# A change to a kernel

A Trainium2 kernel in raw Bass. Each change is traced through the code before it is run; then its result is given, and at the end why.

## The inputs

From the reference program:

~~~python
D_MODEL = 4096
BATCH = 1
SEQ = 256
DEPTH = 1
CHUNK = 64
WINDOW = 128
WIN_CHUNKS = WINDOW // CHUNK
ATTN_HEAD_DIM = 128
ATTN_Q_HEADS = D_MODEL // 256
ATTN_KV_HEADS = ATTN_Q_HEADS // 4
ATTN_WIDTH = ATTN_Q_HEADS * ATTN_HEAD_DIM
KV_WIDTH = ATTN_KV_HEADS * ATTN_HEAD_DIM
HGRN_HEADS = D_MODEL // 256
HGRN_EXPAND = 128
HGRN_HEAD_V = 128
HGRN_WIDTH = HGRN_HEADS * HGRN_EXPAND
HGRN_V_WIDTH = HGRN_HEADS * HGRN_HEAD_V
SPLITS = (ATTN_WIDTH, KV_WIDTH, KV_WIDTH, ATTN_WIDTH,
          HGRN_WIDTH, HGRN_WIDTH, HGRN_V_WIDTH, HGRN_V_WIDTH,
          D_MODEL, D_MODEL)
N_IN = int(sum(SPLITS))
SPLIT_POINTS = tuple(int(p) for p in np.cumsum(SPLITS)[:-1])
EPS = 1e-6
kernel_name = "hybrid_swa_sink_hgrn2_gated_merge"
_drawn_inputs = setup_inputs
def setup_inputs(seed: int = 0) -> dict:
    key = jax.random.key(seed)
    ks = jax.random.split(key, 10)
    f32 = jnp.float32
    x = jax.random.normal(ks[0], (BATCH, SEQ, D_MODEL), f32)
    norm_gain = 1.0 + 0.02 * jax.random.normal(ks[1], (DEPTH, D_MODEL), f32)
    w_in = jax.random.normal(ks[2], (DEPTH, D_MODEL, N_IN), f32) * D_MODEL ** -0.5
    attn_sinks = 0.5 * jax.random.normal(ks[3], (DEPTH, ATTN_Q_HEADS), f32)
    lb_logits = jax.random.normal(ks[4], (DEPTH + 1, HGRN_WIDTH), f32)
    hgrn_norm_gain = 1.0 + 0.02 * jax.random.normal(ks[5], (DEPTH, HGRN_V_WIDTH), f32)
    w_up_attn = jax.random.normal(ks[6], (DEPTH, ATTN_WIDTH, D_MODEL), f32) * ATTN_WIDTH ** -0.5
    w_up_hgrn = jax.random.normal(ks[7], (DEPTH, HGRN_V_WIDTH, D_MODEL), f32) * HGRN_V_WIDTH ** -0.5
    w_out = jax.random.normal(ks[8], (DEPTH, D_MODEL, D_MODEL), f32) * D_MODEL ** -0.5
    final_norm_gain = 1.0 + 0.02 * jax.random.normal(ks[9], (D_MODEL,), f32)
    return {"x": x, "norm_gain": norm_gain, "w_in": w_in, "attn_sinks": attn_sinks,
            "lb_logits": lb_logits, "hgrn_norm_gain": hgrn_norm_gain,
            "w_up_attn": w_up_attn, "w_up_hgrn": w_up_hgrn, "w_out": w_out,
            "final_norm_gain": final_norm_gain}
def setup_inputs(seed=0):
    import zlib
    import numpy as np
    out = dict(_drawn_inputs(seed))
    spreads = {}
    factors = {'norm_gain': 5.871, 'attn_sinks': 8.0, 'hgrn_norm_gain': 8.0, 'final_norm_gain': 2.81}
    for name, (base, spread) in spreads.items():
        noise = np.random.default_rng([zlib.crc32(name.encode()), seed]).standard_normal(out[name].shape)
        drawn = base * np.exp(spread * noise) if base else spread * noise
        out[name] = __import__('jax').numpy.asarray(drawn.astype(out[name].dtype))
    for name, factor in factors.items():
        out[name] = (out[name] * factor).astype(out[name].dtype)
    return out
~~~

## The kernel

This version passes the check below. Parts that the changes do not touch are left out, as marked.

~~~python
from contextlib import ExitStack
import concourse.bass as bass
from concourse import mybir
P = 128
F32 = mybir.dt.float32
F32R = mybir.dt.float32r
ALU = mybir.AluOpType
ACT = mybir.ActivationFunctionType
AX = mybir.AxisListType
AX_X = AX.X
SEQ = 256
TT = SEQ // P
D = 4096
KT = D // P
HD = 128
HEADS = 16
KVH = 4
GH = 4
GROUPS = HEADS // GH
CHUNK = 64
CHUNKS = SEQ // CHUNK
BLK = GH * HD
WID = HEADS * HD
UT = WID // P
NB = D // BLK
# ... lines 26 to 42 left out
T_AM = T_DIAG + P
T_SCAN = T_AM + P + SEEN
T_ID = T_SCAN + SEQ
# ... lines 46 to 53 left out
N_HG = GROUPS * 4 * KT
N_KV = N_HG + 2 * KT
N_AT = N_KV + GROUPS * 2 * KT
# ... lines 57 to 62 stand in the diff
        if isinstance(it, int):
            return (base + per * it + k) // unit
        assert per % unit == 0
        return it * (per // unit) + (base + k) // unit
    return c
def build(nc, x, norm_gain, w_in, attn_sinks, lb_logits, hgrn_norm_gain, w_up_attn, w_up_hgrn,
          w_out, final_norm_gain, tables, out):
    ctx = ExitStack()
    with ctx:
        def sb(name, shape, dt=F32):
            return ctx.enter_context(nc.sbuf_tensor(name, shape, dt))
        def sem(name):
            return ctx.enter_context(nc.semaphore(name))
# ... lines 76 to 84 left out
        k_att = sb("k_att", [P, GH, SEQ])
        v_att = sb("v_att", [P, TT, BLK])
# ... lines 87 to 95 left out
        def at(base, name, shape, dt=F32):
            n = 4
            for s in shape[1:]:
                n *= s
            return nc.alloc_sbuf_tensor_at(name, shape, dt, offset=base), base + n
        a_hi, b1 = at(region_base, "a_hi", [P, UT, SEQ], F32R)
        a_lo, b2 = at(b1, "a_lo", [P, UT, SEQ], F32R)
        b_hi, b3 = at(b2, "b_hi", [P, UT, SEQ], F32R)
        b_lo, _ = at(b3, "b_lo", [P, UT, SEQ], F32R)
        decay, q = at(region_base, "decay", [P, L_X + 1, SEQ])
        lev_m, q = at(q, "lev_m", [P, NL + 1, P])
        at_m, q = at(q, "at_m", [P, TT, P])
        fg, q = at(q, "fg", [P, SEQ])
        kf, q = at(q, "kf", [P, SEQ])
        gl, q = at(q, "gl", [P, SEQ])
        qn, q = at(q, "qn", [P, TT, NEAR])
        cross, q = at(q, "cross", [P, P])
        osq, q = at(q, "osq", [P, TT, HD])
        msq, q = at(q, "msq", [P, 8])
# ... lines 115 to 120 stand in the diff
        lbw, q = at(q, "lbw", [P, 80])
        xr, q = at(region_base, "xr", [P, TT, D])
        fgain, q = at(q, "fgain", [P, D])
        sq_o, q = at(q, "sq_o", [P, BLK])
        proj, _ = at(proj_base, "proj", [P, NB, GH * SEQ])
        sq_x, q = at(proj_base, "sq_x", [P, SQ])
        sq_v, q = at(q, "sq_v", [P, SQ])
        q = proj_base + 4 * 4 * GH * SEQ
        s_sb, q = at(q, "s_sb", [P, P + SEQ])
        p_t, q = at(q, "p_t", [P, 3, P])
        qw, q = at(q, "qw", [P, SEQ])
        aa, q = at(q, "aa", [P, TT, HD])
        mx, q = at(q, "mx", [P, 8])
        negm, q = at(q, "negm", [P, 8])
        rowsum, q = at(q, "rowsum", [P, 8])
        esink, q = at(q, "esink", [P, 8])
        den, q = at(q, "den", [P, 8])
        rden, q = at(q, "rden", [P, 8])
        turn_a, q = at(q, "turn_a", [P, TT, BLK])
        assert q <= proj_base + 4 * NB * GH * SEQ
        sig_b = k_att[:, :, :].rearrange("p h t -> p (h t)").rearrange("p (t n) -> p t n", t=TT)
        y_row = v_att
        acc = ctx.enter_context(nc.psum_tensor("acc", [P, 2, 2 * BLK], F32))
        lev = ctx.enter_context(nc.psum_tensor("lev", [P, 2 * 512], F32))
        mis = ctx.enter_context(nc.psum_tensor("mis", [P, 512], F32))
        outp = ctx.enter_context(nc.psum_tensor("outp", [P, 512], F32))
        w_landed = [sem(f"w_landed{i}") for i in range(RING)]
        hi_ready = sem("hi_ready")
        lo_ready = sem("lo_ready")
        pe_done = sem("pe_done")
        tile0_done = sem("tile0_done")
        ident_in, tab_in, vec_in, sink_in = sem("ident_in"), sem("tab_in"), sem("vec_in"), sem("sink_in")
        x_landed = [sem(f"x_landed{i}") for i in range(len(X_CUTS) - 1)]
        eps_set = sem("eps_set")
        xsq, xsq_v = sem("xsq"), sem("xsq_v")
        xs_sum, xs_root, xs_rs = sem("xs_sum"), sem("xs_root"), sem("xs_rs")
# ... lines 157 to 165 stand in the diff
        ends_used, masked, att_done = sem("ends_used"), sem("masked"), sem("att_done")
        ho_done, osq_done, root_done, rs_done = sem("ho_done"), sem("osq_done"), sem("root_done"), sem("rs_done")
        bb_done, bb_tr, b_hi_done, b_lo_done = sem("bb_done"), sem("bb_tr"), sem("b_hi_done"), sem("b_lo_done")
        qw_done, score_done, s_masked, mx_done, negm_done = sem("qw_done"), sem("score_done"), sem("s_masked"), sem("mx_done"), sem("negm_done")
        unseen_zero = sem("unseen_zero")
# ... lines 171 to 177 stand in the diff
        fs_sum, fs_root, fs_rs, stored = sem("fs_sum"), sem("fs_root"), sem("fs_rs"), sem("stored")
        fin_0, fin_1 = sem("fin_0"), sem("fin_1")
        ident = tab[:, T_ID:T_ID + P]
# ... lines 181 to 187 left out
        def level_scores(t, i):
# ... lines 189 to 191 left out
            elif i in INNER:
                o = lev[:, t * 512 + (i - 1) * half:t * 512 + i * half]
# ... lines 194 to 198 left out
        def near_scores(t):
            return lev[:, (t + 1) * 512 - NEAR:(t + 1) * 512]
        spots = [lev[:, 0:512], lev[:, 512:1024], mis[:, :], outp[:, :]]
        def heads(slot):
            return proj[:, bass.ds(slot, 1), :].rearrange("p one (h t) -> p (one h) t", h=GH)
        def flat(slot):
            return proj[:, bass.ds(slot, 1), :].rearrange("p one n -> p (one n)")
        def rows(slot):
# ... lines 207 to 212 stand in the diff
        @block.sync
        def _(sp):
# ... lines 215 to 219 left out
            def load_steps(n, w, col, steps, first=0):
                with sp.Fori(0, steps // (2 * RING)) as c:
                    for r in range(RING):
                        sp.wait_ge(lo_ready, c * (2 * RING) + n(2 * r - 2 * RING + 2))
                        sp.dma_start(raw[:, r, :, :], w[:, bass.ds(c * (2 * RING) + (first + 2 * r), 2), bass.ds(col, BLK)]
# ... lines 225 to 252 left out
            def load_tail(n, par):
                cols = bass.ds(n * BLK, BLK)
                sp.dma_start(xr[:, :, cols], x_rows[:, :, cols]).then_inc(xr_in[par], 16)
                sp.dma_start(fgain[:, cols], fgain_rows[:, cols]).then_inc(xr_in[par], 16)
# ... lines 257 to 273 left out
        def _(pe):
            def step_r(n, k, par, l_hi, l_lo, kt, last, free, rows_done=None):
# ... lines 276 to 278 left out
                outs = [(acc[:, par, t * BLK:(t + 1) * BLK], slice(t * P, (t + 1) * P)) for t in range(TT)]
# ... lines 280 to 284 left out
                for t, (o, tok) in enumerate(outs):
                    m = nc.tensor.matmul(o, l_hi[:, kt, tok], w_lo[:, s, :], start=False, stop=last)
# ... lines 287 to 299 stand in the diff
                    nc.tensor.matmul(level_scores(t, i), decay[:, i - 1, tok], late_half(decay[:, i - 1, tok], i),
                                     start=True, stop=True)
                nc.tensor.matmul(near_scores(t), kf[:, tok], qn[:, t, :], start=True, stop=True).then_inc(levels_done, 1)
            def hgrn_side(k, hd, slot, b, groups):
                if k == 8:
                    pe.wait_ge(dec_mul, hd(1))
                    nc.tensor.matmul(outp[:, SEQ:SEQ + P], decay[:, L_X, 0:P], decay[:, L_X, P:SEQ],
                                     start=True, stop=True).then_inc(cross_done, 1)
                    for t in range(TT):
                        nc.tensor.matmul(level_scores(t, 0), decay[:, L_END, t * P:(t + 1) * P],
                                         late_half(decay[:, L_G, t * P:(t + 1) * P], 0), start=True, stop=True)
                    levels(0)
                if k == 10:
                    levels(1)
                if k == 20:
                    pe.wait_ge(i_copied, groups)
                    pe.wait_ge(cross_copied, hd(1))
                    pe.wait_ge(att_done, hd(0) * 2 + 2)
                    iv = rows(slot + 2)[:, :, b * HD:(b + 1) * HD]
                    nc.tensor.matmul(outp[:, 0:P], at_m[:, 0, :], iv[:, 0, :], start=True, stop=True)
                    nc.tensor.matmul(outp[:, P:SEQ], at_m[:, 1, :], iv[:, 1, :], start=True, stop=False)
                    m = nc.tensor.matmul(outp[:, P:SEQ], cross[:, :], iv[:, 0, :], start=False, stop=True)
                    m.then_inc(ho_done, 1)
                if k == 28:
                    pe.wait_ge(bb_done, hd(1))
                    for t in range(TT):
                        m = nc.tensor.transpose(mis[:, t * P:(t + 1) * P], bb[:, t, :], ident)
                    m.then_inc(bb_tr, 1)
            def attn_scores(k, hd, g):
                if k == 13:
                    pe.wait_ge(qw_done, hd(1))
                    keys = k_att[:, bass.ds(g, 1), :].rearrange("p one t -> p (one t)")
                    nc.tensor.matmul(lev[:, 0:P], qw[:, 0:P], keys[:, 0:P], start=True, stop=True)
                    nc.tensor.matmul(lev[:, P:P + SEEN], qw[:, P:SEQ], keys[:, SEQ - SEEN:], start=True, stop=True).then_inc(score_done, 1)
            def attn_side(k, hd, g):
                if k == 5:
                    pe.wait_ge(unseen_zero, 1)
                    pe.wait_ge(p_exp, hd(1))
                    for i in range(3):
                        m = nc.tensor.transpose(mis[:, i * P:(i + 1) * P], s_sb[:, i * P:(i + 1) * P], ident)
# ... lines 340 to 346 stand in the diff
                    nc.tensor.matmul(outp[:, P:SEQ], p_t[:, 2, :], vh[:, 1, :], start=False, stop=True).then_inc(pv_done, 1)
                if k == 11:
                    pe.wait_ge(aa_done, hd(1))
                    for t in range(TT):
                        m = nc.tensor.transpose(lev[:, 512 + t * P:512 + (t + 1) * P], aa[:, t, :], ident)
                    m.then_inc(aa_tr, 1)
            pe.wait_ge(vec_in, 48)
            pe.wait_ge(ident_in, 16)
            nc.tensor.transpose(outp[:, 0:80], vrow[0:80, :], ident[0:80, 0:80]).then_inc(vec_tr, 1)
            def input_pair(p):
# ... lines 357 to 361 left out
                for i in range(2):
                    for t in range(TT):
                        kt = 2 * p + i
# ... lines 365 to 372 stand in the diff
                        kk = b * KT + k
# ... lines 374 to 428 stand in the diff
                            attn_scores(k % 16, lambda i, u=k // 16: (GROUPS - 1) * GH + u + 1 + i, GROUPS - 1)
                if side:
# ... lines 431 to 437 left out
            with hinted(pe, NB) as j:
                merge(count(N_AT, N_GATE, j), j, False)
            def project(n, before, first):
                for b in range(2):
                    for k in range(KT):
# ... lines 443 to 450 stand in the diff
        @block.scalar
        def _(act):
            def round_step(n, k, fresh=False):
# ... lines 454 to 457 left out
                nc.scalar.activation(w_hi[:, k % RING, :], raw[:, (k // 2) % RING, k % 2, :], ACT.Copy).then_inc(hi_ready, 1)
            def scaled(rows_sb, par, func):
                for t in range(TT):
                    m = nc.scalar.activation(rows_sb[:, t, :], acc[:, par, t * BLK:(t + 1) * BLK], func, scale=small[:, 8 + t:9 + t])
                return m
            def stage(rows_sb, par, n_end, func):
                act.wait_ge(pe_done, n_end)
                scaled(rows_sb, par, func).then_inc(staged, 1)
            def hgrn_epilogue(b, par, n_end, slot):
                if b == 2:
                    act.wait_ge(pe_done, n_end)
                    scaled(rows(slot + 2), par, ACT.Copy).then_inc(i_copied, 1)
                elif b == 3:
                    act.wait_ge(pe_done, n_end)
# ... lines 472 to 481 stand in the diff
                    nc.scalar.activation(gl[:, :], fg[:, :], ACT.Ln).then_inc(ln_done, 1)
                if k in (28, 30):
# ... lines 484 to 486 left out
            def hgrn_side(k, hd, groups, slot, b):
                if k == 13:
                    act.wait_ge(cross_done, hd(1))
                    nc.scalar.activation(cross[:, :], outp[:, SEQ:SEQ + P], ACT.Copy).then_inc(cross_copied, 1)
                if k == 24:
                    act.wait_ge(ho_done, hd(1))
                    for t in range(TT):
                        m = nc.scalar.activation(osq[:, t, :], outp[:, t * P:(t + 1) * P], ACT.Square, scale=SCALE,
                                                 accum_out=msq[:, t:t + 1])
                    m.then_inc(osq_done, 1)
                    act.wait_ge(osq_done, hd(1))
                    nc.scalar.activation(rs[:, 0:TT], msq[:, 0:TT], ACT.Sqrt, bias=eps_t[:, :]).then_inc(root_done, 1)
                if k == 31:
                    act.wait_ge(bb_tr, hd(1))
                    nc.scalar.activation(b_hi[:, bass.ds(hd(0), 1), :].rearrange("p one t -> p (one t)"), mis[:, 0:SEQ], ACT.Copy,
                                         scale=vec[:, bass.ds(hd(64), 1)]).then_inc(b_hi_done, 1)
            def attn_side(k, hd):
                if k == 5:
                    act.wait_ge(negm_done, hd(1))
                    cuts = (slice(0, P), slice(P + SEQ - SEEN, P + SEQ))
                    for t in range(TT):
                        nc.scalar.activation(s_sb[:, cuts[t]], s_sb[:, cuts[t]], ACT.Exp, bias=negm[:, t:t + 1],
                                             accum_out=rowsum[:, t:t + 1])
                    nc.scalar.activation(esink[:, 0:TT], negm[:, 0:TT], ACT.Exp, bias=sink[:, bass.ds(hd(0), 1)]).then_inc(p_exp, 1)
                if k == 9:
                    act.wait_ge(p_tr, hd(1))
                    nc.scalar.activation(p_t[:, :, :], mis[:, 0:3 * P].rearrange("p (i t) -> p i t", i=3), ACT.Copy).then_inc(pt_copied, 1)
                if k == 15:
                    act.wait_ge(aa_tr, hd(1))
                    nc.scalar.activation(a_hi[:, bass.ds(hd(0), 1), :].rearrange("p one t -> p (one t)"), lev[:, 512:512 + SEQ], ACT.Copy
                                         ).then_inc(a_hi_done, 1)
            def attn_load(k, g, qslot, b):
                if k == 12:
                    nc.scalar.activation(qw[:, :], heads(qslot)[:, b, :], ACT.Copy, scale=SCALE).then_inc(qw_done, 1)
# ... lines 521 to 532 left out
            def input_pair(p):
                act.wait_ge(x_tr, p + 1)
                for i in range(2):
                    kt = 2 * p + i
                    m = nc.scalar.activation(h_hi[:, kt, :], spots[p % 4][:, i * SEQ:(i + 1) * SEQ], ACT.Copy, scale=vec[:, kt:kt + 1])
                m.then_inc(h_hi_done, 1)
# ... lines 539 to 545 stand in the diff
                        if first and b == 0 and k % 2 == 0 and k // 2 + 1 < KT // 2:
                            input_pair(k // 2 + 1)
                        if first and b == 0:
                            if k + 2 < KT:
                                round_step(n, k + 2, fresh=True)
                            if k in SQ_AT:
                                x_squares(SQ_AT.index(k))
                            if k == KT - 2:
                                act.wait_ge(xs_sum, TT)
                                nc.scalar.activation(small[:, 6:8], small[:, 4:6], ACT.Sqrt, scale=1.0 / D, bias=eps_t[:, :]
                                                     ).then_inc(xs_root, 1)
                        else:
                            round_step(n, kk)
                        if first and b == 1 and k == 4:
                            act.wait_ge(sink_in, 16)
# ... lines 561 to 602 stand in the diff
                    elif k >= 16:
# ... lines 604 to 625 stand in the diff
                        else:
# ... lines 627 to 639 stand in the diff
                        if k < 48:
                            attn_load(k % 16, GROUPS - 1, ((GROUPS - 1) % 2) * 2, k // 16 + 1)
                        if k == 7:
                            act.wait_ge(pe_done, n(0))
                            scaled(rows(((GROUPS - 1) % 2) * 2 + 1), 1, ACT.Silu).then_inc(silu_done, 1)
                        attn_side(k % 16, lambda i: h0 + i)
                    if k == KT + 8:
                        act.wait_ge(pe_done, n(KT))
                        scaled(rows(j), 0, ACT.Sigmoid).then_inc(sig_a_done, 1)
                    if k == 2 * KT + 3:
                        act.wait_ge(pe_done, n(2 * KT))
                        scaled(sig_b, 1, ACT.Sigmoid).then_inc(sig_b_done, 1)
            merge(count(N_AT), 0, True)
            with hinted(act, NB) as j:
                merge(count(N_AT, N_GATE, j), j, False)
            def project(n, first, a):
                for b in range(2):
# ... lines 657 to 667 stand in the diff
                for t in range(TT):
                    act.wait_ge(res_done, i * 2 + (t + 1))
# ... lines 670 to 674 left out
            with hinted(act, NB // 2) as m:
                project(count(N_MERGE, 2 * KT, m), False, count(0, 2, m))
            nc.scalar.activation(small[:, 6:7], eps_t[:, :], ACT.Sqrt)
            squares(NB - 1)
# ... lines 679 to 681 left out
            act.wait_ge(gained, NB - 1)
            for i in range(len(FINAL) - 2):
                cols = slice(FINAL[i], FINAL[i + 1])
                nc.scalar.activation(xr[:, 1, cols], xr[:, 1, cols], ACT.Copy, scale=small[:, 5:6]).then_inc(fin_1, 1)
        @block.vector
        def _(dve):
            def rest_step(n, k):
# ... lines 689 to 697 stand in the diff
                    dve.wait_ge(fg_done, hd(1))
                    nc.vector.tensor_scalar(kf[:, :], fg[:, :], -1.0, 1.0, ALU.mult, ALU.add).then_inc(kf_done, 1)
# ... lines 700 to 719 left out
            def hgrn_side(k, hd, z_count, slot, b):
                if k in range(1, 8):
                    qh = heads(slot + 1)[:, b, :]
                    if k in (1, 5):
# ... lines 724 to 730 stand in the diff
                        kv = kf[:, :].rearrange("p (c two m) -> p c two m", two=2, m=m)
                        qv = qh.rearrange("p (c two m) -> p c two m", two=2, m=m)
# ... lines 733 to 766 left out
                if k == 27:
                    dve.wait_ge(rs_done, hd(1))
                    dve.wait_ge(silu_done, z_count)
# ... lines 770 to 778 left out
            def attn_side(k, hd, z_count, zslot, b):
# ... lines 780 to 797 left out
                if k == 12:
                    dve.wait_ge(rden_done, hd(1))
                    dve.wait_ge(pv_done, hd(1))
                    dve.wait_ge(silu_done, z_count)
# ... lines 802 to 848 left out
                    nc.vector.tensor_scalar(oml[:, :], lb[:, :], -1.0, 1.0, ALU.mult, ALU.add).then_inc(lb_ready, 1)
# ... lines 850 to 855 stand in the diff
                            if k + 2 < KT:
# ... lines 857 to 869 left out
                        if not side and b == 1:
                            lower_bound(k)
# ... lines 872 to 879 stand in the diff
                            hgrn_ahead(k, lambda i, b=b: hd(b + 1 + i), g, prev_slot, b + 1)
            hgrn_group(count(0), count(-GH, GH, 0), 0, 0, 4, False)
            with hinted(dve, GROUPS) as g:
                hgrn_group(count(0, 4 * KT, g), count(-GH, GH, g), g, (g % 2) * 4, ((g + 1) % 2) * 4, True)
            last_set = ((GROUPS - 1) % 2) * 4
# ... lines 885 to 892 stand in the diff
            with hinted(dve, GROUPS) as g:
                n = count(N_KV, 2 * KT, g)
                hd = count(-GH, GH, g)
# ... lines 896 to 911 stand in the diff
                        nc.vector.tensor_tensor(flat(j), flat(j), acc[:, 0, :], ALU.mult).then_inc(ya_done, 1)
            def add_b(j, n_end):
# ... lines 914 to 916 left out
                nc.vector.tensor_tensor(sb_flat, sb_flat, acc[:, 1, :], ALU.mult).then_inc(yb_part, 1)
# ... lines 918 to 923 stand in the diff
            def residual(i, par, n_end):
                cols = bass.ds(i * BLK, BLK)
                for t in range(TT):
# ... lines 927 to 930 left out
                    nc.vector.tensor_tensor(xr[:, t, cols], xr[:, t, cols], acc[:, par, t * BLK:(t + 1) * BLK], ALU.add
# ... lines 932 to 937 left out
            def project(n, first, a):
                for b in range(2):
                    for k in range(KT):
                        if first and b == 0 and k in Y_AT:
                            j = Y_AT.index(k)
# ... lines 943 to 951 stand in the diff
                                residual(a(b - 1), (b - 1) % 2, n(b * KT))
# ... lines 953 to 955 left out
            with hinted(dve, NB // 2) as m:
                project(count(N_MERGE, 2 * KT, m), False, count(0, 2, m))
            dve.wait_ge(xr_in[1], (NB // 2) * 32)
            residual(NB - 1, 1, N_MERGE + NB * KT)
            dve.wait_ge(rsq_done, 2 * NB)
# ... lines 961 to 963 left out
            dve.wait_ge(gained, NB - 1)
# ... lines 965 to 976 left out
def constant_tables(np):
# ... lines 978 to 984 left out
    for tile in range(TT):
        first = T_AM + tile * P
# ... lines 987 to 1011 left out
~~~

## The check

Each version is built for the chip and then run in the instruction-level simulator with its race detector on. The run must end, and the outputs must be finite and agree with the reference within bounds. A version can fail by a data race, a semaphore race, a deadlock, NaN or inf, wrong values, a read of memory that it has not written, or a refusal by the build. The simulator fills memory that was never written with NaN and refuses most reads of bytes that still belong to an earlier tile.

## Change 1, to the kernel above

~~~diff
--- before.py
+++ after.py
@@ -57,6 +57,15 @@
 N_GATE = 2 * KT + 2 * UT
 N_MERGE = N_AT + NB * N_GATE
 LEVEL_ARGS = [22, 23, 24, 25, 26]
+SUB = 32
+SUBS = P // SUB
+HG_TURN = {20: [0], 29: [1], 30: [2, 3], 0: [4], 8: [5, 6], 9: [7, 8], 10: [9, 10], 11: [11, 12], 12: [13, 14], 14: [15]}
+QA_FIRST = {14: [0], 16: [1], 18: [2, 3], 20: [4, 5], 21: [6, 7], 22: [8, 9], 23: [10, 11], 24: [12, 13], 25: [14, 15]}
+QA_FROM = 9
+Y_FROM = 4
+HG_STAGE = 17
+HG_FROM = 20
+HG_COPY = 15
 Y_AT = [0, 2] + [GH * (j - 1) for j in range(2, NB)]
 def count(base, per=0, it=0):
     def c(k=0, unit=1):
@@ -115,6 +124,7 @@
         rs, q = at(q, "rs", [P, 8])
         bb, q = at(q, "bb", [P, TT, HD])
         turn_h, q = at(q, "turn_h", [P, TT, BLK])
+        land_h, q = at(q, "land_h", [P, GH, SEQ])
         assert q <= b2
         x_in, q = at(region_base, "x_in", [P, TT, D])
         vrow, q = at(q, "vrow", [80, P])
@@ -157,9 +167,10 @@
         x_tr, h_hi_done, h_lo_done = sem("x_tr"), sem("h_hi_done"), sem("h_lo_done")
         vec_tr, vec_ready = sem("vec_tr"), sem("vec_ready")
         lb_chain, lb_exp, lb_ready = sem("lb_chain"), sem("lb_exp"), sem("lb_ready")
-        sig_f_done = sem("sig_f_done")
-        staged, turned = sem("staged"), sem("turned")
-        silu_done, i_copied, kv_copied, qa_copied = sem("silu_done"), sem("i_copied"), sem("kv_copied"), sem("qa_copied")
+        staged = sem("staged")
+        f_turned, q_turned, k_turned, qa_turned = sem("f_turned"), sem("q_turned"), sem("k_turned"), sem("qa_turned")
+        f_ready, q_ready, qa_ready = sem("f_ready"), sem("q_ready"), sem("qa_ready")
+        silu_done, i_copied, v_copied = sem("silu_done"), sem("i_copied"), sem("v_copied")
         fg_done, kf_done, ln_done, g_done = sem("fg_done"), sem("kf_done"), sem("ln_done"), sem("g_done")
         dec_args, dec_done, dec_mul = sem("dec_args"), sem("dec_done"), sem("dec_mul")
         levels_done, cross_done, cross_copied = sem("levels_done"), sem("cross_done"), sem("cross_copied")
@@ -171,7 +182,7 @@
         p_exp, den_done, rden_done = sem("p_exp"), sem("den_done"), sem("rden_done")
         p_tr, pt_copied, pv_done, aa_done, aa_tr, a_hi_done, a_lo_done = sem("p_tr"), sem("pt_copied"), sem("pv_done"), sem("aa_done"), sem("aa_tr"), sem("a_hi_done"), sem("a_lo_done")
         sig_a_done, sig_b_done, ya_done, yb_part, y_done = sem("sig_a_done"), sem("sig_b_done"), sem("ya_done"), sem("yb_part"), sem("y_done")
-        y_turned, y_back = sem("y_turned"), sem("y_back")
+        y_turned, y_ready = sem("y_turned"), sem("y_ready")
         y_hi_done, y_lo_done = sem("y_hi_done"), sem("y_lo_done")
         xr_in = [sem("xr_in0"), sem("xr_in1")]
         res_done, rsq_done, gained = sem("res_done"), sem("rsq_done"), sem("gained")
@@ -207,6 +218,7 @@
             return proj[:, bass.ds(slot, 1), :].rearrange("p one (t n) -> p (one t) n", t=TT)
         def hinted(engine, end):
             return nc.Fori(1, end, engines=(engine.engine,), hint_back_edge=True)
+        land = heads(NB - 1)
         def x_piece(col):
             return next(i for i in range(len(X_CUTS) - 1) if X_CUTS[i] <= col < X_CUTS[i + 1])
         block = ctx.enter_context(nc.Block())
@@ -287,13 +299,6 @@
                     if last and t == 0 and rows_done is not None:
                         m.then_inc(rows_done, 1)
                 m.then_inc(pe_done, 1)
-            def turn(par, rows_sb, n_staged):
-                pe.wait_ge(staged, n_staged)
-                for t in range(TT):
-                    for c in range(GH):
-                        m = nc.tensor.transpose(acc[:, par, c * SEQ + t * P:c * SEQ + (t + 1) * P],
-                                                rows_sb[:, t, c * P:(c + 1) * P], ident)
-                m.then_inc(turned, 1)
             def levels(t):
                 tok = slice(t * P, (t + 1) * P)
                 for i in INNER:
@@ -340,7 +345,7 @@
                     m.then_inc(p_tr, 1)
                 if k == 8:
                     pe.wait_ge(pt_copied, hd(1))
-                    pe.wait_ge(kv_copied, 2)
+                    pe.wait_ge(v_copied, 1)
                     vh = v_att[:, :, bass.ds(g * HD, HD)]
                     nc.tensor.matmul(outp[:, 0:P], p_t[:, 0, :], vh[:, 0, :], start=True, stop=True)
                     nc.tensor.matmul(outp[:, P:SEQ], p_t[:, 1, :], vh[:, 0, :], start=True, stop=False)
@@ -365,8 +370,8 @@
                         m = nc.tensor.transpose(spots[p % 4][:, (i * TT + t) * P:(i * TT + t + 1) * P],
                                                 x_in[:, t, kt * P:(kt + 1) * P], ident)
                 m.then_inc(x_tr, 1)
-            def hgrn_group(n, g, hd, nt, prev_slot, side):
-                before = [(i_copied, g), (silu_done, g * 2), (sig_f_done, g + 1), (silu_done, g * 2 + 1)]
+            def hgrn_group(n, g, hd, prev_slot, side):
+                before = [(i_copied, g), (silu_done, g), (staged, g * 2 + 1), (staged, g * 2 + 2)]
                 for b in range(4):
                     free = before[b] if side or b >= 2 else None
                     for k in range(KT):
@@ -374,55 +379,42 @@
                         if not side and b == 0 and k % 2 == 0:
                             pe.wait_ge(h_lo_done, k // 2 + 1)
                         step_r(n, kk, b % 2, h_hi, h_lo, k, k == KT - 1, free)
-                        if k == 16 and b in (1, 2):
-                            turn((b - 1) % 2, turn_h, nt(b))
                         if side:
                             hgrn_side(k, lambda i, b=b: hd(b + i), prev_slot, b, g)
                         elif b == 0 and k % 2 == 0 and k // 2 + 3 < KT // 2:
                             input_pair(k // 2 + 3)
             for p in range(3):
                 input_pair(p)
-            hgrn_group(count(0), 0, None, count(0), 4, False)
+            hgrn_group(count(0), 0, None, 4, False)
             with hinted(pe, GROUPS) as g:
-                hgrn_group(count(0, 4 * KT, g), g, count(-GH, GH, g), count(0, 2, g), ((g + 1) % 2) * 4, True)
+                hgrn_group(count(0, 4 * KT, g), g, count(-GH, GH, g), ((g + 1) % 2) * 4, True)
             last_set = ((GROUPS - 1) % 2) * 4
             n = count(N_HG)
-            before = [(i_copied, GROUPS), (silu_done, 2 * GROUPS), (kv_copied, 1), (kv_copied, 2)]
+            before = [(i_copied, GROUPS), (silu_done, GROUPS), (staged, 2 * GROUPS + 1), (v_copied, 1)]
             for b in range(4):
                 for k in range(KT):
                     kk = b * KT + k
                     free = before[b]
                     step_r(n, kk, b % 2, h_hi, h_lo, k, k == KT - 1, free)
-                    if k == 16 and b in (1, 3):
-                        turn((b - 1) % 2, turn_h, 2 * GROUPS + {1: 1, 3: 2}[b])
                     hgrn_side(k, lambda i, b=b: (GROUPS - 1) * GH + b + i, last_set, b, GROUPS)
                     if b == 3 and k >= 16:
+                        if k == 28:
+                            pe.wait_ge(k_turned, 1)
                         attn_scores(k % 16, lambda i: i, 0)
-            def attn_blocks(n, hd, g, nt):
-                before = [(qa_copied, g + 1), (silu_done, g + (2 * GROUPS + 1))]
+            def attn_blocks(n, hd, g):
+                before = [(staged, g + (2 * GROUPS + 2)), (silu_done, g + (GROUPS + 1))]
                 for b in range(2):
                     for k in range(KT):
                         kk = b * KT + k
                         step_r(n, kk, b % 2, h_hi, h_lo, k, k == KT - 1, before[b])
-                        if k == 7 and b == 1:
-                            turn(0, turn_a, nt(1))
                         attn_side(k % 16, lambda i, u=kk // 16: hd(u + i), g)
                         attn_scores(k % 16, lambda i, u=kk // 16: hd(u + 1 + i), g if kk < 48 else g + 1)
             with hinted(pe, GROUPS) as g:
-                attn_blocks(count(N_KV, 2 * KT, g), count(-GH, GH, g), g - 1, count(2 * GROUPS + 1, 1, g))
-            def y_turn(j):
-                pe.wait_ge(y_done, j + 1)
-                for t in range(TT):
-                    for c in range(GH):
-                        m = nc.tensor.transpose(lev[:, c * SEQ + t * P:c * SEQ + (t + 1) * P],
-                                                y_row[:, t, c * P:(c + 1) * P], ident)
-                m.then_inc(y_turned, 1)
+                attn_blocks(count(N_KV, 2 * KT, g), count(-GH, GH, g), g - 1)
             def merge(n, j, side):
-                before = [(qa_copied, GROUPS), (silu_done, 3 * GROUPS)] if side else [(ya_done, j), (yb_part, j)]
+                before = [(staged, 3 * GROUPS + 1), (silu_done, 2 * GROUPS)] if side else [(ya_done, j), (yb_part, j)]
                 for k in range(2 * KT):
                     step_r(n, k, k // KT, h_hi, h_lo, k % KT, k % KT == KT - 1, before[k // KT])
-                    if not side and k == 8:
-                        y_turn(j - 1)
                     if side:
                         attn_side(k % 16, lambda i, u=k // 16: (GROUPS - 1) * GH + u + i, GROUPS - 1)
                         if k < 48:
@@ -443,8 +435,6 @@
                         if first and b == 0 and k % GH == 0:
                             pe.wait_ge(y_lo_done, k // GH + 1)
                         step_r(n, b * KT + k, b, h_hi, h_lo, k, k == KT - 1, before[b], tile0_done)
-                        if first and b == 0 and k == 8:
-                            y_turn(NB - 1)
             project(count(N_MERGE), [(ya_done, NB), (yb_part, NB)], True)
             with hinted(pe, NB // 2) as m:
                 project(count(N_MERGE, 2 * KT, m), [(res_done, m * 4 - 2), (res_done, m * 4)], False)
@@ -472,10 +462,10 @@
                     scaled(rows(slot + 3), par, ACT.Silu).then_inc(silu_done, 1)
                 else:
                     stage(turn_h, par, n_end, ACT.Sigmoid if b == 0 else ACT.Silu)
-            def hgrn_turned(b, par, n_turned, slot):
-                if b < 2:
-                    act.wait_ge(turned, n_turned)
-                    nc.scalar.activation(flat(slot + b), acc[:, par, :], ACT.Copy).then_inc(sig_f_done if b == 0 else silu_done, 1)
+            def hgrn_copy(b, g, slot):
+                act.wait_ge(f_turned if b == 0 else q_turned, g + 1)
+                nc.scalar.activation(flat(slot + b), land_h[:, :, :].rearrange("p h t -> p (h t)"), ACT.Copy
+                                     ).then_inc(f_ready if b == 0 else q_ready, 1)
             def hgrn_ahead(k, hd):
                 if k == 20:
                     act.wait_ge(fg_done, hd(1))
@@ -539,7 +529,7 @@
             input_pair(0)
             round_step(count(0), 0, fresh=True)
             round_step(count(0), 1, fresh=True)
-            def hgrn_group(n, hd, g, nt, slot, prev_slot, side, first=False):
+            def hgrn_group(n, hd, g, slot, prev_slot, side, first=False):
                 for b in range(4):
                     for k in range(KT):
                         kk = b * KT + k
@@ -561,42 +551,36 @@
                             act.wait_ge(xs_rs, 1)
                             act.wait_ge(lb_chain, 2)
                             nc.scalar.activation(lbw[:, 0:32], lbw[:, 0:32], ACT.Exp).then_inc(lb_exp, 1)
-                        if k == 12 and not (first and b == 0):
+                        if k == (HG_STAGE if b in (1, 2) else 12) and not (first and b == 0):
                             pb = (b - 1) % 4
                             hgrn_epilogue(pb, pb % 2, n(b * KT), slot if b else prev_slot)
-                        if k == 21 and not (first and b == 0):
-                            hgrn_turned((b - 1) % 4, (b - 1) % 2, nt(b), slot if b else prev_slot)
+                        if k == HG_COPY and b >= 2:
+                            hgrn_copy(b - 2, g, slot)
                         if side:
                             hgrn_side(k, lambda i, b=b: hd(b + i), g, prev_slot, b)
                         if side or b == 3:
                             hgrn_ahead(k, lambda i, b=b: hd(b + 1 + i))
-            hgrn_group(count(0), count(-GH, GH, 0), 0, count(0), 0, 4, False, first=True)
+            hgrn_group(count(0), count(-GH, GH, 0), 0, 0, 4, False, first=True)
             with hinted(act, GROUPS) as g:
-                hgrn_group(count(0, 4 * KT, g), count(-GH, GH, g), g, count(0, 2, g), (g % 2) * 4, ((g + 1) % 2) * 4, True)
+                hgrn_group(count(0, 4 * KT, g), count(-GH, GH, g), g, (g % 2) * 4, ((g + 1) % 2) * 4, True)
             last_set = ((GROUPS - 1) % 2) * 4
             n = count(N_HG)
             for b in range(4):
                 for k in range(KT):
                     if b == 3 and k == 28:
-                        act.wait_ge(qa_copied, 1)
+                        act.wait_ge(qa_ready, 1)
                     round_step(n, b * KT + k)
+                    if b == 1 and k == HG_STAGE:
+                        stage(turn_h, 0, n(KT), ACT.Copy)
                     if k == 12:
                         if b == 0:
                             hgrn_epilogue(3, 1, n(0), last_set)
-                        elif b == 1:
-                            stage(turn_h, 0, n(KT), ACT.Copy)
                         elif b == 2:
                             act.wait_ge(pe_done, n(2 * KT))
-                            scaled(v_att, 1, ACT.Copy).then_inc(kv_copied, 1)
-                        else:
+                            scaled(v_att, 1, ACT.Copy).then_inc(v_copied, 1)
+                        elif b == 3:
+                            act.wait_ge(k_turned, 1)
                             stage(turn_h, 0, n(3 * KT), ACT.Copy)
-                    if k == 21:
-                        if b == 1:
-                            act.wait_ge(turned, 2 * GROUPS + 1)
-                            nc.scalar.activation(k_att[:, :, :], acc[:, 0, :].rearrange("p (h t) -> p h t", h=GH), ACT.Copy).then_inc(kv_copied, 1)
-                        elif b == 3:
-                            act.wait_ge(turned, 2 * GROUPS + 2)
-                            nc.scalar.activation(flat(0), acc[:, 0, :], ACT.Copy).then_inc(qa_copied, 1)
                     hgrn_side(k, lambda i, b=b: (GROUPS - 1) * GH + b + i, GROUPS, last_set, b)
                     if b < 3:
                         hgrn_ahead(k, lambda i, b=b: (GROUPS - 1) * GH + b + 1 + i)
@@ -604,22 +588,21 @@
                         attn_load(k % 16, 0, 0, 0)
             with hinted(act, GROUPS) as g:
                 n = count(N_KV, 2 * KT, g)
-                nt = count(2 * GROUPS + 1, 1, g)
                 hd = count(-GH, GH, g)
                 for b in range(2):
                     for k in range(KT):
                         kk = b * KT + k
                         if k % 16 == 12:
-                            act.wait_ge(qa_copied, g if kk < 48 else g + 1)
+                            act.wait_ge(qa_ready, g if kk < 48 else g + 1)
                         round_step(n, kk)
                         if k == 7 and b == 0:
                             act.wait_ge(pe_done, n(0))
                             scaled(rows(((g + 1) % 2) * 2 + 1), 1, ACT.Silu).then_inc(silu_done, 1)
                         if k == 7 and b == 1:
                             stage(turn_a, 0, n(KT), ACT.Copy)
-                        if k == 12 and b == 1:
-                            act.wait_ge(turned, nt(1))
-                            nc.scalar.activation(flat((g % 2) * 2), acc[:, 0, :], ACT.Copy).then_inc(qa_copied, 1)
+                        if k == QA_FROM + SUBS * SUBS and b == 1:
+                            act.wait_ge(qa_turned, g)
+                            nc.scalar.activation(flat((g % 2) * 2), flat(NB - 1), ACT.Copy).then_inc(qa_ready, 1)
                         attn_side(k % 16, lambda i, u=kk // 16: hd(u + i))
                         if kk < 48:
                             attn_load(k % 16, g - 1, ((g + 1) % 2) * 2, kk // 16 + 1)
@@ -627,13 +610,13 @@
                             attn_load(k % 16, g, (g % 2) * 2, 0)
             def y_copy(j):
                 act.wait_ge(y_turned, j + 1)
-                nc.scalar.activation(flat(j), lev[:, :], ACT.Copy).then_inc(y_back, 1)
+                nc.scalar.activation(flat(j), flat(NB - 1), ACT.Copy).then_inc(y_ready, 1)
             def merge(n, j, side):
                 for k in range(N_GATE):
                     if side and k == 12:
-                        act.wait_ge(qa_copied, GROUPS)
+                        act.wait_ge(qa_ready, GROUPS)
                     round_step(n, k)
-                    if not side and k == 12:
+                    if not side and k == Y_FROM + SUBS * SUBS + 1:
                         y_copy(j - 1)
                     if side and k < 2 * KT:
                         h0 = (GROUPS - 1) * GH + k // 16
@@ -657,11 +640,9 @@
                     for k in range(KT):
                         if first and b == 0 and k in Y_AT:
                             j = Y_AT.index(k)
-                            act.wait_ge(y_back, j + 1)
+                            act.wait_ge(y_ready, j + 1)
                             nc.scalar.activation(h_hi[:, j * GH:(j + 1) * GH, :], heads(j), ACT.Copy).then_inc(y_hi_done, 1)
                         round_step(n, b * KT + k)
-                        if first and b == 0 and k == 12:
-                            y_copy(NB - 1)
                         if k == 6 and not (first and b == 0):
                             squares(a(b - 1))
             def squares(i):
@@ -689,9 +670,19 @@
                 dve.wait_ge(hi_ready, n(k + 1))
                 nc.vector.tensor_tensor(w_lo[:, k % RING, :], raw[:, (k // 2) % RING, k % 2, :],
                                         w_hi[:, k % RING, :].bitcast(F32), ALU.subtract).then_inc(lo_ready, 1)
+            def turn_part(dst, rows_sb, i):
+                a, q = i // SUBS, i % SUBS
+                src = rows_sb[a * SUB:(a + 1) * SUB].rearrange("p t (h q r) -> p q t h r", h=GH, q=SUBS)[:, q]
+                to = dst[q * SUB:(q + 1) * SUB].rearrange("p h (t a j) -> p a t h j", t=TT, a=SUBS)[:, a]
+                return nc.vector.transpose(to, src)
+            def hgrn_turn(k, dst, done):
+                for i in HG_TURN.get(k, []):
+                    m = turn_part(dst, turn_h, i)
+                    if i == SUBS * SUBS - 1:
+                        m.then_inc(done, 1)
             def hgrn_ahead(k, hd, f_count, slot, b):
                 if k == 18:
-                    dve.wait_ge(sig_f_done, f_count)
+                    dve.wait_ge(f_ready, f_count)
                     dve.wait_ge(lb_ready, 2)
                     f = heads(slot)[:, b, :]
                     nc.vector.tensor_scalar(fg[:, :], f, oml[:, bass.ds(hd(0), 1)], lb[:, bass.ds(hd(0), 1)], ALU.mult, ALU.add).then_inc(fg_done, 1)
@@ -724,7 +715,7 @@
                         dve.wait_ge(dec_done, hd(0) * 2 + (k + 3) // 4)
                     if k == 1:
                         dve.wait_ge(kf_done, hd(1))
-                        dve.wait_ge(silu_done, z_count - 1)
+                        dve.wait_ge(q_ready, z_count)
                     if k in INNER:
                         m = HALVES[k]
                         dv = decay[:, k - 1, :].rearrange("p (c two m) -> p c two m", two=2, m=m)
@@ -850,6 +841,13 @@
             def hgrn_group(n, hd, g, slot, prev_slot, side):
                 for b in range(4):
                     for k in range(KT):
+                        if k == HG_FROM and b == 1:
+                            dve.wait_ge(staged, g * 2 + 1)
+                            if side:
+                                dve.wait_ge(q_ready, g)
+                        if k == HG_FROM and b == 2:
+                            dve.wait_ge(staged, g * 2 + 2)
+                            dve.wait_ge(f_ready, g + 1)
                         if not side and b == 0 and k % 2 == 0 and k // 2 + 1 < KT // 2:
                             input_pair(k // 2 + 1)
                         if not side and b == 0:
@@ -872,8 +870,12 @@
                         if not side and b == 1 and k == 0:
                             dve.wait_ge(h_lo_done, KT // 2)
                             nc.vector.memset(lev_m[:, :, :], 0.0)
+                        if b == 1 and k > HG_STAGE or b == 2 and k < HG_STAGE:
+                            hgrn_turn(k, land_h, f_turned)
+                        if b == 2 and k > HG_STAGE or b == 3 and k < HG_STAGE:
+                            hgrn_turn(k, land_h, q_turned)
                         if side:
-                            hgrn_side(k, lambda i, b=b: hd(b + i), g * 2, prev_slot, b)
+                            hgrn_side(k, lambda i, b=b: hd(b + i), g, prev_slot, b)
                         if b == 3:
                             hgrn_ahead(k, lambda i: hd(GH + i), g + 1, slot, 0)
                         elif side:
@@ -885,8 +887,19 @@
             n = count(N_HG)
             for b in range(4):
                 for k in range(KT):
+                    if k == HG_FROM and b == 1:
+                        dve.wait_ge(staged, 2 * GROUPS + 1)
+                    if k == min(QA_FIRST) and b == 3:
+                        dve.wait_ge(staged, 2 * GROUPS + 2)
                     rest_step(n, b * KT + k)
-                    hgrn_side(k, lambda i, b=b: (GROUPS - 1) * GH + b + i, 2 * GROUPS, last_set, b)
+                    if b == 1 and k > HG_STAGE or b == 2 and k < HG_STAGE:
+                        hgrn_turn(k, k_att, k_turned)
+                    if b == 3:
+                        for i in QA_FIRST.get(k, []):
+                            m = turn_part(heads(0), turn_h, i)
+                            if i == SUBS * SUBS - 1:
+                                m.then_inc(qa_ready, 1)
+                    hgrn_side(k, lambda i, b=b: (GROUPS - 1) * GH + b + i, GROUPS, last_set, b)
                     if b < 3:
                         hgrn_ahead(k, lambda i, b=b: (GROUPS - 1) * GH + b + 1 + i, GROUPS, last_set, b + 1)
             nc.vector.memset(s_sb[:, P:P + SEQ - SEEN], 0.0).then_inc(unseen_zero, 1)
@@ -896,16 +909,27 @@
                 for b in range(2):
                     for k in range(KT):
                         kk = b * KT + k
+                        if b == 1 and k == QA_FROM:
+                            dve.wait_ge(staged, g + (2 * GROUPS + 2))
+                            dve.wait_ge(qa_ready, g)
                         rest_step(n, kk)
-                        attn_side(k % 16, lambda i, u=kk // 16: hd(u + i), g + 2 * GROUPS, ((g + 1) % 2) * 2 + 1, kk // 16)
+                        attn_side(k % 16, lambda i, u=kk // 16: hd(u + i), g + GROUPS, ((g + 1) % 2) * 2 + 1, kk // 16)
+                        if b == 1 and QA_FROM <= k < QA_FROM + SUBS * SUBS:
+                            m = turn_part(land, turn_a, k - QA_FROM)
+                            if k == QA_FROM + SUBS * SUBS - 1:
+                                m.then_inc(qa_turned, 1)
             def merge(n, j, side):
                 for k in range(N_GATE):
+                    if not side and k == Y_FROM:
+                        dve.wait_ge(y_done, j)
                     rest_step(n, k)
                     if side and k < 2 * KT:
                         zs = ((GROUPS - 1) % 2) * 2 + 1
-                        attn_side(k % 16, lambda i: (GROUPS - 1) * GH + k // 16 + i, 3 * GROUPS, zs, k // 16)
+                        attn_side(k % 16, lambda i: (GROUPS - 1) * GH + k // 16 + i, 2 * GROUPS, zs, k // 16)
                     if k == 3 and not side:
                         add_b(j - 1, n(0))
+                    if not side:
+                        y_turn(k, y_turned)
                     if k == 2 * KT + UT + 3:
                         dve.wait_ge(pe_done, n(2 * KT + UT))
                         dve.wait_ge(sig_a_done, j + 1)
@@ -918,6 +942,11 @@
                 dve.wait_ge(yb_part, j + 1)
                 dve.wait_ge(ya_done, j + 1)
                 nc.vector.tensor_tensor(y_row[:, :, :].rearrange("p t n -> p (t n)"), flat(j), sb_flat, ALU.add).then_inc(y_done, 1)
+            def y_turn(k, done):
+                if Y_FROM <= k < Y_FROM + SUBS * SUBS:
+                    m = turn_part(land, y_row, k - Y_FROM)
+                    if k == Y_FROM + SUBS * SUBS - 1:
+                        m.then_inc(done, 1)
             merge(count(N_AT), 0, True)
             with hinted(dve, NB) as j:
                 merge(count(N_AT, N_GATE, j), j, False)
@@ -943,9 +972,13 @@
                             dve.wait_ge(y_hi_done, j + 1)
                             nc.vector.tensor_tensor(h_lo[:, j * GH:(j + 1) * GH, :], heads(j),
                                                     h_hi[:, j * GH:(j + 1) * GH, :].bitcast(F32), ALU.subtract).then_inc(y_lo_done, 1)
+                        if first and b == 0 and k == Y_FROM:
+                            dve.wait_ge(y_done, NB)
                         rest_step(n, b * KT + k)
                         if first and b == 0 and k == 3:
                             add_b(NB - 1, N_MERGE)
+                        if first and b == 0:
+                            y_turn(k, y_ready)
                         if not (first and b == 0):
                             if k == 3:
                                 dve.wait_ge(xr_in[(b - 1) % 2], (a(b - 1, 2) + 1) * 32)
~~~

### Trace

1. The hunks, in order.
 - Constants: 32-row sub-blocks, schedules `HG_TURN` and `QA_FIRST`, and start steps.
 - `land_h` is added to the scratch region below `b2`.
 - Semaphores are renamed and split by purpose.
 - `land = heads(NB - 1)`, which is proj slot 7.
 - PE: `turn` and `y_turn` go, and the `before` lists change.
 - ACT: stages move to `HG_STAGE`; copies read `land_h` or slot 7 instead of PSUM.
 - DVE: `turn_part` and its calls, with new waits; counts on `silu_done` shrink.
 - Projection: DVE itself raises `y_ready` for the last block.

2. Does one `turn_part` compute the same transpose? For i=6, a=1 and q=2. `src` is partitions 32:64, free pattern t (step 512), h (step 128), r (step 1), starting at 64. `to` is partitions 64:96, t (step 128), h (step 256), j (step 1), starting at 32. Each 32x32 block gives out[r,t,h,j] = in[j,t,h,r]. So feature h*128+64+r lands on partition 64+r, at token t*128+32+j, in head h. That is the removed PE layout `c * SEQ + t * P`. Both operands have three free dims, 256 elements and a last run of 32, in SBUF fp32. The Trainium skill (VectorE, transpose paths) gives DVE 32x32 blocks SBUF to SBUF. Input and output may start in different quadrants: there is only one input, so the two-input hang does not apply.

3. Are all 16 parts done? `HG_TURN` in time order: k=20, 29, 30 give 0, 1, 2, 3; the next block's k=0, 8..12, 14 give 4..15. `QA_FIRST` gives 0..15 over k=14..25. The loops from 9 and from 4 each run 16 steps. Part 15 is last in every case and carries the increment.

4. Hgrn group g, `turn_h`. ACT b=1 k=17 stages f, making `staged` 2g+1; DVE b=1 k=20 waits for exactly that. DVE raises `f_turned` to g+1 at b=2 k=14. ACT b=2 k=15 waits for it, copies, and raises `f_ready`; at k=17 it overwrites `turn_h` with q, after all reads. DVE b=2 k=20 waits for `staged` 2g+2 and `f_ready` g+1, so `land_h` is free. `q_turned` comes at b=3 k=14, and the copy at k=15. The next group's stage follows that wait, and its first write to `land_h` waits for `q_ready` g. Group 0 has no earlier landing data and skips that wait correctly.

5. Can these waits block? ACT at k=15 needs DVE only through k=14, whose `rest_step` wants `hi_ready` n(15), already issued by ACT. DVE at k=20 needs ACT only through k=17. PE block 2 waits for `staged` 2g+1, made in ACT block 1; block 3 waits for 2g+2, made in ACT block 2. That stage wants only `pe_done` of an earlier block. No cycle forms in the printed lines.

6. PSUM halves. Blocks 0 and 1 are freed by `staged`, block 2 by `i_copied`, block 3 by `silu_done`. With q no longer raising `silu_done`, it is one per group: `(silu_done, g)` matches. In the last four blocks K frees at `staged` 9, V at `v_copied` 1, and QA at `staged` 10. `attn_blocks` receives g-1 = 0, 1, 2 and waits for `staged` 10, 11, 12 and `silu_done` 5, 6, 7. ACT produces `staged` 11, 12, 13 at b=1 k=7 and `silu_done` 5, 6, 7 at b=0 k=7. `merge` wants 3*4+1=13 and 2*4=8; the eighth `silu_done` is its own k=7, before PE k=32. All agree.

7. DVE consumer counts. `hgrn_side` gets g: at k=1 it waits for `q_ready` g, and at k=27 for `silu_done` g, both for the previous group's data. In attention, `g + GROUPS` is 5, 6, 7 and the merge uses 8. `hgrn_ahead` at b=3 k=18 wants `f_ready` g+1, produced at b=2 k=15. These close.

8. K and first QA. K is staged at b=1 k=17 and turned straight into `k_att` by b=2 k=14. ACT waits for `k_turned` at b=3 k=12 before restaging. PE waits for it at k=28, one step before scores at k=29. Does the first QA in slot 0 hit live data? The last group uses slots 4..7; slot 0 held group 2's f, whose DVE reads ended earlier. ACT waits for `qa_ready` 1 before k=28, and DVE makes it at k=25.

9. Does slot 7 overlap the attention scratch? From slot 4: 384+384+256+256+6*8+1024 = 2352 floats, and slot 7 begins at 3072. Clear. Its previous content, the last z gate, is consumed by DVE in `hgrn_side` before the attention loop.

10. Attention g=1: `staged` 11 at ACT k=7; DVE k=9 waits for 11 and `qa_ready` 1; part 15 falls at k=24; ACT k=25 waits for `qa_turned` 1, copies into slot 2 and makes `qa_ready` 2, which its wait at k=28 needs. g=3 gives `staged` 13 and `qa_ready` 4 = `GROUPS`, the merge wait. Could DVE k≤24 depend on ACT past k=25? The body of its `attn_side` is mostly left out; the latest printed feeder for its parts at DVE k≤24 sits at ACT k%16=5, i.e. k=21.

11. Merge j=1: `add_b(0)` at k=3 raises `y_done` to 1; DVE waits for 1 before k=4, so the same-engine read of `y_row` is fenced. Parts run at k=4..19, and ACT copies at k=21 into slot 0. At j=2, DVE writes slot 7 again with no wait on `y_ready`. Is that unordered against ACT's read? DVE k=4 first waits for `hi_ready` of that step, raised by an ACT instruction behind the copy. The Trainium skill (PSUM, sequencer section) calls ScalarE's queue strict FIFO, and the increment rides on that later activation's completion. Ordered.

12. Merge j=7 is tightest: slot 7 is also `rows(7)`. Landing ends at k=19, the copy out is at k=21, and the sigmoid goes in at k=40, both on ACT. In the projection `add_b(7)` reads slot 7 at k=3, DVE waits for `y_done` 8, then lands in slot 7 itself.

13. `y_ready` has two producers. ACT supplies 1..7 before the projection; DVE supplies 8 at k=19, behind ACT's projection `hi_ready`. ACT waits for 8 at k=24. No wait can be met by the wrong increment. `qa_ready` is alike: DVE first, then ACT after waiting for 1.

14. Old sync removed with `y_turn`: ACT rewrites `sig_b` at k=67, after `y_turned` j, which follows `add_b` on DVE. `y_row` is rewritten by the engine that reads it, behind its own `dve.wait_ge(yb_part, j + 1)` in `add_b`, whose increment rides on a DVE instruction after those reads. This holds.

15. `land_h` adds 8192 bytes. The bound is `q <= b2`, 32768 bytes; `L_X`, `NL` and `NEAR` are left out, so the sum cannot be formed. Its alias `x_in` ends exactly at `b2`, so `lbw` and `vrow` are untouched, and `x_in` is last read in block 0, before DVE b=1 k=20. Later `a_lo` writes follow on DVE, after ACT's last `land_h` read at b=3 k=15.

16. Nothing followed leads to a failure. The riskiest new access is slot 7 rewritten each merge pass; `dve.wait_ge(hi_ready, n(k + 1))` closes it. The residual risk is the hidden space assertion and builder rules for the block transpose. The forecast is a pass.

Verdict before the run: it passes the check (chance of passing: 83 in 100).

### Result

The version passed the check.

## Why change 1 passed

A near version failed with a data race:

~~~text
RaceCondition: Single-core race (core 0)
WRITE(turn_h_65) without proper synchronization with prior op READ(turn_h_65) which is DVE instruction #144, but this WRITE is only synchronized with DVE instructions through #143.
Prior Instruction I-12811 : DVE StreamTranspose out=[dt.float32@land_h_66_set+32864:[[1024, 32], [128, 2], [256, 4], [1, 32]]] in=[dt.float32@turn_h_65_set+98336:[[1024, 32], [128, 8], [1, 32]]] 
Current Instruction I-9275 : ACT Activation wait:S[pe_done]>=64 out=[dt.float32@turn_h_65_set:[[1024, 128], [1, 512]]] in=[dt.float32@acc_set+1024:[[2048, 128], [1, 512]], 0, dt.float32@small_set+8:[[16, 128], [1, 1]], 0] func=ActivationFunctionType.Silu 
~~~

From that version to this one:

~~~diff
--- before.py
+++ after.py
@@ -64,7 +64,7 @@
 QA_FROM = 9
 Y_FROM = 4
-HG_STAGE = 16
+HG_STAGE = 17
 HG_FROM = 20
-HG_COPY = 17
+HG_COPY = 15
 Y_AT = [0, 2] + [GH * (j - 1) for j in range(2, NB)]
 def count(base, per=0, it=0):
~~~

The easiest place to break is the reuse of `turn_h` between f and q. DVE reads staged f in block 2 through k=14. ACT then writes q over it with `stage(turn_h, ...)` in the same block.

Here `HG_COPY` is 15 and `HG_STAGE` is 17. ACT therefore first runs `act.wait_ge(f_turned if b == 0 else q_turned, g + 1)`. Part 15 raises `f_turned`, so all sixteen reads precede the write.

The near version had stage 16 and copy 17, which put the only `f_turned` wait behind the overwrite. Its message shows an ACT Silu into `turn_h` waiting for `pe_done` >= 64, which is `n(2*KT)` of group 0. The prior read is an unordered `StreamTranspose`. Its input offset 98336 = 96*1024+32 and output offset 32864 = 32*1024+96 give a=3, q=1. That is part 13, run at k=12. ACT was ordered only through DVE #143, likely by the weight-ring wait in left-out lines; the read is #144.

The rule comes from the message and the code: a buffer's rewrite on another engine must follow a wait covering its last read. Moving the stage to 17 without moving the copy to 15 is not run.

On a chip. No chip run of this version is shown, and a pass in the simulator leaves that open.

The trace in hindsight. The forecast was right. Step 4 decided it: it places the `f_turned` wait at k=15 before the overwrite at k=17, the order the near version lacked.

Step 15 is false in "`land_h` adds 8192 bytes": [P, GH, SEQ] in fp32 is 4*256*4 = 4096 bytes per partition. Its bound of 32768 bytes is right.

Step 16 names slot 7 as riskiest; the near version's fault was in `turn_h`, which step 4 had closed.

Steps 5, 10 and 15 leaned partly on left-out lines: the ring waits, the `attn_side` body and the space sum. The pass settles for the simulator that the space assertion, the block transpose operands and those waits hold.

To carry over. When a staging buffer is turned by one engine in pieces spread over steps and refilled by another, check that the refilling engine's wait on the last piece stands before the refill in its own program order, not merely before the copy of the result.
